# A change to a kernel

A Trainium2 kernel in Tile. Each change is traced through the code before it is run; then its result is given, and at the end why.

## The inputs

From the reference program:

~~~python
D_MODEL = 1024
BATCH = 1
SEQ = 512
DEPTH = 1
DEC_BATCH = 1
DEC_SEQ = 2048
PAST_LEN = 128
HEAD_DIM = 64
DIFF_HEADS = D_MODEL // (4 * HEAD_DIM)
DIFF_VDIM = 2 * HEAD_DIM
DIFF_WIDTH = DIFF_HEADS * DIFF_VDIM
SWA_HEADS = D_MODEL // (2 * HEAD_DIM)
SWA_KV_HEADS = SWA_HEADS // 4
SWA_GROUP = SWA_HEADS // SWA_KV_HEADS
SWA_WIDTH = SWA_HEADS * HEAD_DIM
MIX_WIDTH = DIFF_WIDTH + SWA_WIDTH
WINDOW = 128
BLOCK = 128
QBLOCK = 128
N_EXPERTS = 16
EXPERT_FF = 1024
CAPACITY_FACTOR = 2
ROPE_THETA = 10000.0
EPS = 1e-6
W_DQ = DIFF_HEADS * 2 * HEAD_DIM
W_DK = DIFF_HEADS * 2 * HEAD_DIM
W_DV = DIFF_WIDTH
W_SQ = SWA_HEADS * HEAD_DIM
W_SK = SWA_KV_HEADS * HEAD_DIM
W_SV = SWA_KV_HEADS * HEAD_DIM
IN_WIDTH = W_DQ + W_DK + W_DV + W_SQ + W_SK + W_SV
kernel_name = "hymba_diff_band_gqa_expert_choice_encoder"
_drawn_inputs = setup_inputs
def setup_inputs(seed: int = 0) -> dict:
    key = jax.random.key(seed)
    ks = jax.random.split(key, 24)
    f32 = jnp.float32
    nrm = lambda k, shape, s: jax.random.normal(k, shape, f32) * s
    gain = lambda k, shape: 1.0 + 0.05 * jax.random.normal(k, shape, f32)
    return {
        "x_prompt": nrm(ks[0], (BATCH, SEQ, D_MODEL), 1.0),
        "x_sample": nrm(ks[1], (DEC_BATCH, DEC_SEQ, D_MODEL), 1.0),
        "attn_norm": gain(ks[2], (DEPTH, D_MODEL)),
        "w_in": nrm(ks[3], (DEPTH, D_MODEL, IN_WIDTH), D_MODEL ** -0.5),
        "diff_q_norm": gain(ks[4], (DEPTH, HEAD_DIM)),
        "diff_k_norm": gain(ks[5], (DEPTH, HEAD_DIM)),
        "lambda_q1": nrm(ks[6], (DEPTH, HEAD_DIM), 0.1),
        "lambda_k1": nrm(ks[7], (DEPTH, HEAD_DIM), 0.1),
        "lambda_q2": nrm(ks[8], (DEPTH, HEAD_DIM), 0.1),
        "lambda_k2": nrm(ks[9], (DEPTH, HEAD_DIM), 0.1),
        "diff_subln": gain(ks[10], (DEPTH, DIFF_VDIM)),
        "swa_q_norm": gain(ks[11], (DEPTH, HEAD_DIM)),
        "swa_k_norm": gain(ks[12], (DEPTH, HEAD_DIM)),
        "swa_sink": nrm(ks[13], (DEPTH, SWA_HEADS), 0.5),
        "w_out": nrm(ks[14], (DEPTH, MIX_WIDTH, D_MODEL), MIX_WIDTH ** -0.5),
        "ffn_norm": gain(ks[15], (DEPTH, D_MODEL)),
        "w_router": nrm(ks[16], (DEPTH, D_MODEL, N_EXPERTS), D_MODEL ** -0.5),
        "w_gate": nrm(ks[17], (DEPTH, N_EXPERTS, D_MODEL, EXPERT_FF), D_MODEL ** -0.5),
        "w_up": nrm(ks[18], (DEPTH, N_EXPERTS, D_MODEL, EXPERT_FF), D_MODEL ** -0.5),
        "w_down": nrm(ks[19], (DEPTH, N_EXPERTS, EXPERT_FF, D_MODEL), EXPERT_FF ** -0.5),
    }
def setup_inputs(seed=0):
    import zlib
    import numpy as np
    out = dict(_drawn_inputs(seed))
    spreads = {}
    factors = {'lambda_q1': 87.24,
     'lambda_k2': 100.924,
     'swa_q_norm': 6.672,
     'swa_k_norm': 8.0,
     'swa_sink': 8.0,
     'lambda_k1': 3.313}
    for name, (base, spread) in spreads.items():
        noise = np.random.default_rng([zlib.crc32(name.encode()), seed]).standard_normal(out[name].shape)
        drawn = base * np.exp(spread * noise) if base else spread * noise
        out[name] = __import__('jax').numpy.asarray(drawn.astype(out[name].dtype))
    for name, factor in factors.items():
        out[name] = (out[name] * factor).astype(out[name].dtype)
    return out
~~~

## The kernel

This version passes the check below. Parts that the changes do not touch are left out, as marked.

~~~python
import math
from contextlib import ExitStack
import concourse.bass as bass
import concourse.tile as tile
from concourse import mybir
from concourse.masks import make_identity
F32 = mybir.dt.float32
F32R = mybir.dt.float32r
BF = mybir.dt.bfloat16
I32 = mybir.dt.int32
AF = mybir.ActivationFunctionType
OP = mybir.AluOpType
AX = mybir.AxisListType.X
PSUM = bass.MemoryType.PSUM
DRAM = bass.MemoryType.DRAM
P = 128
D = 1024
KD = D // P
HD = 64
NS, NP = 16, 4
NB = NS + NP
T = NB * P
HEADS = 4
# ... lines 24 to 27 left out
SCALE = 1.0 / math.sqrt(HD)
# ... lines 29 to 31 left out
class Plan:
    def __init__(s):
        s.ops, s.last, s.readers, s.rings = [], {}, {}, {}
    def listed(s, ring):
        return [] if ring is None else ring if isinstance(ring, list) else [ring]
    def place(s, ring):
        for name, n, key in s.listed(ring):
            s.rings.setdefault(name, []).append((key, []))
    def op(s, turn, engine, length, f, *args, r=(), w=(), ring=None):
        i = len(s.ops)
        deps = {s.last[k] for k in [*r, *w] if k in s.last}
        for k in w:
            deps |= s.readers.pop(k, set())
            s.last[k] = i
        for name, n, key in s.listed(ring):
            keys = s.rings.setdefault(name, [])
            if keys:
                deps |= set(keys[-1][1][:1])
            if len(keys) >= n:
                deps |= set(keys[-n][1])
            keys.append((key, []))
        for k in r:
            s.readers.setdefault(k, set()).add(i)
        for keys in s.rings.values():
            for key, users in keys:
                if key in r or key in w:
                    users.append(i)
        s.ops.append((engine, length, f, args, deps - {i}, turn))
        return i
    def run(s):
        n = len(s.ops)
        after = [[] for _ in range(n)]
        left = [len(o[4]) for o in s.ops]
        for i, o in enumerate(s.ops):
            for d in o[4]:
                after[d].append(i)
        free, wait, ready = {}, {}, [0.0] * n
        for i in range(n):
            if not left[i]:
                wait.setdefault(s.ops[i][0], []).append(i)
        order = []
        for _ in range(n):
            best = None
            for e, c in wait.items():
                if c:
                    t = max(free.get(e, 0.0), min(ready[i] for i in c))
                    turn, i = min((s.ops[i][5], i) for i in c if ready[i] <= t)
                    if best is None or (t, turn, i) < best[:3]:
                        best = t, turn, i, e
            t, _, i, e = best
            wait[e].remove(i)
            order.append((t, i))
            end = free[e] = t + s.ops[i][1]
            for j in after[i]:
                lat = 0.0 if s.ops[j][0] == e else 0.2 if e == "pe" else 0.1
                ready[j] = max(ready[j], end + lat)
                left[j] -= 1
                if not left[j]:
                    wait.setdefault(s.ops[j][0], []).append(j)
        for t, i in sorted(order):
            s.ops[i][2](*s.ops[i][3])
def hybrid_encoder_kernel(tc, a, out_s, out_p):
    nc = tc.nc
    ctx = ExitStack()
    def pool(stack, name, bufs=1, space=None, side=None):
        if space is DRAM:
            return stack.enter_context(tc.tile_pool(name=name, bufs=bufs, space=space))
        kw = {} if space is None else {"space": space}
        if side is not None:
            kw["side"] = side
        return stack.enter_context(tc.tile_pool(name=name, bufs=bufs, reuse_waits="tile", **kw))
    with ctx:
# ... lines 104 to 107 left out
        q_d = dram.tile([HEADS, 2, P, T], F32, name="q_d")
        k_d = dram.tile([HEADS, 2, P, T], F32, name="k_d")
# ... lines 110 to 114 left out
        rstd_all = keep.tile([P, NB], F32, name="rstd_all")
        epsx_all = keep.tile([P, NB], F32, name="epsx_all")
        attn_g = cst.tile([P, KD], F32, name="attn_g")
        ident = cst.tile([P, P], F32, name="ident")
# ... lines 119 to 121 left out
        subln8 = cst.tile([P, 2 * HD], F32, name="subln8")
# ... lines 123 to 133 left out
        def split_w(hi, lo, raw, gain=None):
            if gain is None:
                nc.scalar.activation(hi, raw, AF.Copy)
                nc.vector.tensor_sub(lo, raw, hi.bitcast(F32))
            else:
                nc.scalar.activation(hi, raw, AF.Copy, scale=gain)
                nc.vector.scalar_tensor_tensor(lo, raw, gain, hi.bitcast(F32), op0=OP.mult, op1=OP.subtract)
        def mm3(out, xh, xl, wh, wl, start, stop):
            nc.tensor.matmul(out, xh, wh, start=start, stop=False)
            nc.tensor.matmul(out, xh, wl, start=False, stop=False)
            nc.tensor.matmul(out, xl, wh, start=False, stop=stop)
        def posblk(b):
# ... lines 146 to 153 stand in the diff
            wk = pool(st, "wkA", 2)
            first = ExitStack()
            wr = pool(first, "wrA", 2, side="right")
            xtp = pool(first, "xtA", 3, side="right")
            ps = pool(st, "psA", 2, PSUM)
            ps1 = pool(st, "psA1", 1, PSUM)
            def load_xr(b):
                xr = xrp.tile([P, KD, P], F32, name="xr")
                nc.sync.dma_start(xr, a["xT"][b])
                return xr
            def x_tiles(p=None):
                return [(p or xsp).tile([P, KD, P], F32R, name=f"x{c}", bufs=1 if p else 2) for c in "hl"]
            def split_x(xr, eng=nc.vector, p=None):
                xh, xl = x_tiles(p)
                nc.scalar.activation(xh, xr, AF.Copy)
# ... lines 169 to 187 left out
            def load_cs():
                cs = []
                for i in range(2):
                    t = xtp.tile([P, NS, HD], F32, name="cs", tag="xtok")
                    nc.sync.dma_start(t, a["cos_sin"][:, i])
                    cs.append(t)
                return cs
            def load_g(name):
                return bcast_row(wk.tile([P, HD], F32, name="grow"), a[name], HD)
            def rope_table(cs, g, i, eng=nc.vector):
                gc = one.tile([P, NS, HD], F32, name=f"gc{i}")
                gs = one.tile([P, NS, HD], F32, name=f"gs{i}")
                eng.tensor_mul(gc, cs[0], g[:, None, :].to_broadcast([P, NS, HD]))
# ... lines 201 to 203 left out
            def squares(z, n):
                sq = wk.tile([P, 512], F32, name="sq")
                nc.scalar.activation(sq[:, :n], z, AF.Square)
                return sq
            def rope_1(z, G, tab, b, sq_first=True, eng=nc.gpsimd):
                n = G * HD
                if sq_first:
                    sq = squares(z, n)
                gc, gs = tab
                pb = posblk(b)
                t1 = (wk.tile([P, 512], F32, name="t1") if G == 8 else smp.tile([P, P], F32, name="t1k", bufs=2))
                t2 = wk.tile([P, 512], F32, name="t2")
                nc.vector.tensor_tensor(t1[:, :n].rearrange("p (g d) -> p g d", d=HD),
                                        z.rearrange("p (g d) -> p g d", d=HD),
                                        gc[:, pb, None, :].to_broadcast([P, G, HD]), op=OP.mult)
# ... lines 219 to 223 left out
                if not sq_first:
                    sq = squares(z, n)
                return t1, sq, G, b
            def rope_2(r):
                t1, sq, G, b = r
                n = G * HD
                ss = wk.tile([P, 8], F32, name="ss")
                nc.vector.tensor_reduce(ss[:, :G], sq[:, :n].rearrange("p (g d) -> p g d", d=HD), axis=AX, op=OP.add)
                nc.vector.tensor_scalar(ss[:, :G], ss[:, :G], 1.0 / HD, epsx_all[:, b:b + 1], op0=OP.mult, op1=OP.add)
# ... lines 233 to 237 left out
            def rope_b(r, eng=nc.vector):
                t1, f, G = r
                v = t1[:, :G * HD].rearrange("p (g d) -> p g d", d=HD)
                eng.tensor_tensor(v, v, f[:, :G, None].to_broadcast([P, G, HD]), op=OP.mult)
            def split_pairs(pk, q, n):
                for h in range(n):
                    nc.tensor.transpose(pk[:, h, :], q[:, h * P:(h + 1) * P], ident)
                hl = wk.tile([P, HEADS, 2, P], F32R, name="hl")
                nc.scalar.activation(hl[:, :n, 0, :], pk[:, :n], AF.Copy)
                nc.vector.tensor_sub(hl[:, :n, 1, :], pk[:, :n], hl[:, :n, 0, :].bitcast(F32))
                return hl
            def store_pairs(dst, q, b):
                pk = ps1.tile([P, HEADS, P], F32, name="pk", tag="pk")
                hl = split_pairs(pk, q, HEADS)
                nc.sync.dma_start(dst[:, :, :, b * P:(b + 1) * P].rearrange("h s p t -> p (h s) t"),
                                  hl.rearrange("p h s t -> p (h s) t").bitcast(F32))
            def zt(tag="z"):
                return ps.tile([P, 512], F32, name=tag, tag=tag)
            def mm_k(z, xhl, w, k, n=512):
                mm3(z, xhl[0][:, k, :], xhl[1][:, k, :], w[0][k][:, :n], w[1][k][:, :n], k == 0, k == KD - 1)
            def proj(z, xhl, w, n=512, at=None):
                for k in range(KD):
                    mm_k(z, xhl, w, k, n)
                    if at is not None:
                        at(k)
# ... lines 263 to 269 left out
            raws.append(load_w(a["w_in"][0], 1, True))
            xr[2] = load_xr(2)
            nc.vector.memset(nhalf, -0.5)
            make_identity(nc, ident)
# ... lines 274 to 279 left out
            Z, R, X = {}, {}, {}
            W = [new_w(wp0, "w0")]
            X[0] = split_x(xr[0])
            for k in range(KD):
                split_k(W[0], raws[k // 4][:, k % 4, :], k)
                if k == 1:
                    X[1] = split_x(xr[1])
            for b in range(2):
                Z[b, 0] = zt()
            for k in range(KD):
                for b in range(2):
                    mm_k(Z[b, 0], X[b], W[0], k)
# ... lines 292 to 294 left out
            raws.append(load_w(a["w_in"][1], 1, True))
            xt = load_xtok(0)
            xr[3] = load_xr(3)
            X[2] = split_x(xr[2], nc.gpsimd, xtp)
            W.append(new_w(wp1, "w1"))
            Z[2, 0] = zt("bt")
            proj(Z[2, 0], X[2], W[0])
            def rope_now(b, c):
                R[b, c] = rope_1(Z[b, c], 8, tabs[c], b, True, nc.vector)
            def norm_now(b, c):
                R[b, c] = rope_2(R[b, c])
                rope_b(R[b, c])
# ... lines 307 to 316 left out
            tabs.append(rope_table(cs, gs[1], 1))
            rope_b(R[0, 0])
            for b in range(2):
                Z[b, 1] = zt()
            for k in range(KD):
                for b in range(2):
                    mm_k(Z[b, 1], X[b], W[1], k)
# ... lines 324 to 335 left out
            X[3] = split_x(xr[3])
            xr[4] = load_xr(4)
            R[0, 1] = rope_2(R[0, 1])
            Z[2, 1] = zt("bt")
            def at_2(k):
                if k == 2:
                    store_pairs(q_d, R[2, 0][0], 2)
                    rope_b(R[0, 1])
# ... lines 344 to 346 left out
            proj(Z[2, 1], X[2], W[1], 512, at_2)
# ... lines 348 to 352 left out
            wv = new_w(wpv, "wv")
            def consts_1():
# ... lines 355 to 360 left out
                bcast_row(subln8, a["diff_subln"], 2 * HD)
                lam = one.tile([P, 4, HD], F32, name="lam", tag="misc")
                for i, n in enumerate(("q1", "k1", "q2", "k2")):
                    bcast_row(lam[:, i], a["lambda_" + n], HD)
# ... lines 365 to 375 left out
            RING = 4
            SQ, SV, SM, RK, RQ, M8, PS, PT, PO, BO = ({} for _ in range(10))
            for b in range(3, NB):
                end = b == NB - 1
                def at_q(k):
                    if b in (4, 5) and k % 2:
                        split_k(wv, raws[b - 4][:, k // 2, :], 4 * (b - 4) + k // 2)
# ... lines 383 to 387 left out
                    if k == 5:
                        rope_b(R[b - 1, 1])
                def at_k(k):
                    if k == 2:
                        store_pairs(k_d, R[b - 1, 1][0], b - 1)
                    if k == 6:
                        rope_b(R[b, 0])
                if b == 3:
                    raws = [load_w(a["w_in"][2], h, True) for h in range(2)]
                Z[b, 0] = zt()
                proj(Z[b, 0], X[b], W[0], 512, at_q)
                R[b, 0] = rope_a(Z[b, 0], 8, tabs[0], b)
                nxt = (b + 1) % NB
                X[nxt] = split_x(xr[nxt])
                if end:
                    wq = new_w(wp0, "w0")
# ... lines 404 to 410 left out
                if b + 2 < NB:
                    xt = load_xtok(b + 2)
                Z[b, 1] = zt()
                proj(Z[b, 1], X[b], W[1], 512, at_k)
                R[b, 1] = rope_a(Z[b, 1], 8, tabs[1], b)
                xr[(b + 2) % NB] = load_xr((b + 2) % NB)
                if b == NB - 3:
                    raws = [load_w(a["w_in"][3], h) for h in range(2)]
                if b == NB - 2:
                    cs = load_cs()
                    g_q, g_k = load_g("swa_q_norm"), load_g("swa_k_norm")
                if b == 8:
                    lam = consts_1()
                if b == 10:
                    consts_2(lam)
            w1 = wp1.tile([P, 2 * KD * 512], F32R, name="w1")
            t = w1[:, :2 * KD * 256].rearrange("p (s k n) -> p s k n", s=2, k=KD)
            wkv = [[t[:, s, k] for k in range(KD)] for s in range(2)]
# ... lines 429 to 436 stand in the diff
            proj(z0, X[0], wv, 512, lambda k: store_pairs(q_d, R[NB - 1, 0][0], NB - 1) if k == 7 else None)
            for k in range(KD):
                split_k(wkv, kv_raw[:, k, :], k)
            rope_b(R[NB - 1, 1])
            tab_k = rope_table(cs, g_k, 1)
            values(0, z0)
            first.close()
            smp = pool(st, "smA", 1, side="right")
            ptp = pool(st, "ptA", 2, side="right")
            mask3 = smp.tile([P, 3 * P], F32, name="mask3")
            nc.vector.memset(mask3[:, P:2 * P], 0.0)
            nc.vector.tensor_scalar(mask3[:, 0:P], jp_i, 0.0, NEG, op0=OP.is_lt, op1=OP.mult)
            nc.vector.tensor_scalar(mask3[:, 2 * P:], jp_i, 0.0, NEG, op0=OP.is_gt, op1=OP.mult)
            def store_k(b):
                t1, f, G = RK[b]
                kd = smp.tile([P, 2, 2, HD], F32, name="kd", bufs=2)
                nc.vector.tensor_tensor(kd, t1.rearrange("p (g d) -> p g d", d=HD)[:, :, None].to_broadcast([P, 2, 2, HD]),
# ... lines 454 to 469 stand in the diff
            def store_qi(b, i):
                half = [slice(r * HD, (r + 1) * HD) for r in range(2)]
                if i == 0:
                    pk = PS[b] = ps1.tile([P, HEADS, P], F32, name="pk", tag="pk")
                    for p in range(HEADS):
                        nc.tensor.transpose(pk[:, p, :], RQ[b][0][:, p * P:(p + 1) * P], ident)
                elif i == 1:
                    SQ[b] = sq2 if b % 2 else smp.tile([P, HEADS, 2, P], F32R, name="sqs", bufs=1)
                    for r in range(2):
                        nc.scalar.activation(SQ[b][half[r], :, r], PS[b][half[r]], AF.Copy)
                else:
                    qs, pk = SQ[b], PS.pop(b)
                    for r in range(2):
                        nc.vector.tensor_sub(qs[half[1 - r], :, r], pk[half[r]], qs[half[r], :, r].bitcast(F32))
                    SQ[b] = qs.rearrange("p h r t -> p (h r) t")
            def window(b):
                first, last = (0, NS - 1) if b < NS else (NS, NB - 1)
                lo_b, hi_b = max(b - 1, first), min(b + 1, last)
                return lo_b, hi_b - lo_b + 1
            def band_s(b, h):
                lo_b, nk = window(b)
                keys = slice(lo_b % RING * P, (lo_b % RING + nk) * P)
                w = nk * P
                g = h // 4
                s = PS[b, h] = ps.tile([P, 3 * P], F32, name="bs")
                nc.tensor.matmul(s[:, :w], SQ[b][:, h, :], skT[:, g, 0, keys], start=True, stop=False)
                nc.tensor.matmul(s[:, :w], SQ[b][:, h, :], skT[:, g, 1, keys], start=False, stop=True)
            def band_m(b, h):
# ... lines 498 to 500 left out
                if h == 0:
                    M8[b] = wk.tile([P, 5, 8], F32, name="m8")
                s = PS.pop((b, h))
                sm = SM[b, h] = smp.tile([P, 3 * P], F32, name="sm", bufs=7)
                nc.vector.tensor_tensor_reduce(sm[:, :w], s[:, :w], mask3[:, m0:m0 + w], scale=1.0,
                                               scalar=NEG, op0=OP.add, op1=OP.max, accum_out=M8[b][:, 4, h:h + 1])
            def band_p(b, c):
                m8 = M8[b]
                hs = slice(2 * c, 2 * c + 2)
                nc.vector.scalar_tensor_tensor(m8[:, 0, hs], m8[:, 4, hs], -SCALE, nsink[:, hs], op0=OP.mult, op1=OP.min)
                nc.vector.tensor_sub(m8[:, 1, hs], m8[:, 0, hs], nsink[:, hs])
            def band_e(b, h):
                w = window(b)[1] * P
                m8 = M8[b]
                sm = SM[b, h]
                nc.scalar.activation(sm[:, :w], sm[:, :w], AF.Exp, bias=m8[:, 0, h:h + 1], scale=SCALE,
                                     accum_out=m8[:, 2, h:h + 1])
                if h % 2:
                    nc.scalar.activation(m8[:, 1, h - 1:h + 1], m8[:, 1, h - 1:h + 1], AF.Exp)
            def band_n(b, c):
                m8 = M8[b]
                hs = slice(2 * c, 2 * c + 2)
                nc.vector.tensor_add(m8[:, 2, hs], m8[:, 2, hs], m8[:, 1, hs])
                nc.vector.reciprocal(m8[:, 3, hs], m8[:, 2, hs])
# ... lines 525 to 528 left out
            def band_t(b, h):
                nk = window(b)[1]
                p = PS[b, h] = ps.tile([P, 3, P], F32, name="bt")
                sm = SM.pop((b, h))
                for j in range(nk):
                    nc.tensor.transpose(p[:, j, :], sm[:, j * P:(j + 1) * P], ident)
            def band_h(b, h):
# ... lines 536 to 539 left out
                nc.scalar.activation(PT[b, c][:, 0, :nk, i], PS[b, h][:, :nk], AF.Copy)
            def band_l(b, h):
# ... lines 542 to 544 left out
                nc.vector.tensor_sub(pt[:, 1, :nk, i], PS.pop((b, h))[:, :nk], pt[:, 0, :nk, i].bitcast(F32))
            def band_v(b, c):
                lo_b, nk = window(b)
                g = c // 2
                pt = PT.pop((b, c))
                if c % 2 == 0:
                    PO[b, g] = ps1.tile([P, 2, 2, P], F32, name="po", tag="po")
# ... lines 552 to 555 left out
                                         start=(n == 0), stop=(n == 2 * nk - 1))
                        n += 1
            def band_o(b, g, i):
                po = PO[b, g].rearrange("p c i t -> p (c i) t")
                if i == 0:
                    o = BO[b, g] = wk.tile([P, 4, P], F32, name="bo", tag="vv" if b < NB - 1 else "t2")
                    nc.scalar.activation(o[:HD], po[HD:], AF.Copy)
                elif i == 1:
                    o = BO[b, g]
                    nc.vector.tensor_add(o[:HD], o[:HD], po[:HD])
                else:
                    nc.gpsimd.dma_start(so_d[g * 4 * HD:(g + 1) * 4 * HD, b * P:(b + 1) * P].rearrange("(i d) t -> d i t", d=HD),
                                        BO[b, g][:HD])
            def kv_post(b, z):
                r1 = rope_1(z[:, :128], 2, tab_k, b, False)
                v = smp.tile([P, 2, 2, HD], F32R, name="sv", bufs=5)
                zv = z[:, 128:256].rearrange("p (g d) -> p g d", g=2)
                nc.scalar.activation(v[:, :, 0], zv, AF.Copy, scale=rstd_all[:, b:b + 1])
                return r1, v, zv
            def kv_post2(b, r1, v, zv):
                nc.vector.scalar_tensor_tensor(v[:, :, 1], zv, rstd_all[:, b:b + 1], v[:, :, 0].bitcast(F32),
                                               op0=OP.mult, op1=OP.subtract)
                SV[b] = v.rearrange("p g s d -> p g (s d)")
# ... lines 579 to 584 stand in the diff
                k = slice(2 * i, 2 * i + 2)
                xh, xl = X[b]
                nc.scalar.activation(xh[:, k], xr[b][:, k], AF.Copy)
                nc.gpsimd.tensor_sub(xl[:, k], xr[b][:, k], xh[:, k].bitcast(F32))
            events = []
            clock = [0]
            def at(dt, f, *args):
                events.append((clock[0] + dt, len(events), f, args))
            def tick(dt):
                clock[0] += dt
                while True:
                    due = [e for e in events if e[2] is not None and e[0] <= clock[0]]
                    if not due:
                        return
                    e = min(due, key=lambda e: e[:2])
                    events[e[1]] = (e[0], e[1], None, None)
                    e[2](*e[3])
            def part_k(b):
                zk = zt()
                proj(zk[:, :256], X[b], wkv, 256, lambda k: tick(1))
                kv = kv_post(b, zk)
                at(3, kv_post2, b, *kv)
                at(14, store_k, b)
                at(22, store_k2, b)
            def part_q(b):
                z = zt()
# ... lines 611 to 622 stand in the diff
                pm = [(b, i, "m") for i in (h - 1, h)]
                m8 = (b, "m8", c)
                ops = [(1, "pe", 0.32, [("q", b)], [s], ("bs", 2, s), band_s, h),
                       (1, "dve", 0.47, [s], [m], [("sm", 7, m)] + ([("m8", 2, (b, "m8"))] if h == 0 else []), band_m, h)]
                if odd:
                    ops += [(1, "dve", 0.15, pm, [m8], None, band_p, c),
                            (3, "act", 0.5, [m8], pm[:1], None, band_e, h - 1),
                            (7, "act", 0.6, [m8], pm[1:], None, band_e, h),
                            (11, "dve", 0.15, pm, [m8], None, band_n, c),
                            (11, "pool", 0.55, [m8], pm[:1], None, band_d, h - 1),
                            (11, "pool", 0.55, [m8], pm[1:], None, band_d, h)]
                ops += [(30, "pe", 0.33, [m], [t], ("bt", 2, t), band_t, h),
                        (30, "act", 0.45, [t], [pt], None if odd else ("pt", 2, pt), band_h, h),
                        (30, "dve", 0.47, [t], [pt], None, band_l, h)]
                if odd:
                    ops.append((38, "pe", 0.66, [pt], [po], ("po", 1, po) if c % 2 == 0 else None, band_v, c))
                if h % 4 == 3:
                    ops += [(40, e, d, [po], [o], r, band_o, g, i) for i, (e, d, r) in enumerate(
                        (("act", 0.55, ("vv" if b < NB - 1 else "t2", 2, o)), ("dve", 0.6, None), ("pool", 1.1, None)))]
                return ops
            def band(b):
                for h in range(8):
# ... lines 645 to 660 stand in the diff
            store_pairs(k_d, R[NB - 1, 1][0], NB - 1)
            for i in range(4):
                next_x(1, i)
            part_k(0)
            xr[2] = load_xr(2)
            for b in range(1, NB):
                if b + 2 < NB:
                    xr[b + 2] = load_xr(b + 2)
                if b + 1 < NB:
                    for i in range(4):
                        at(4 + 8 * i, next_x, b + 1, i)
                if b >= 2:
# ... lines 673 to 679 stand in the diff
        kp1 = pool(stay, "kC1")
        kp0 = pool(stay, "kC0")
        mxp = pool(stay, "mxD", 2)
        with ExitStack() as st:
            qp = pool(st, "qC", 2)
            pp = pool(st, "pC", 2)
            vp = pool(st, "vC", 2)
            wk = pool(st, "wkC", 6)
            pss = pool(st, "psC", 3, PSUM)
# ... lines 689 to 696 stand in the diff
                load_k(k, k_d[h, :, :, :NS * P].rearrange("s (c d) t -> d c s t", d=HD))
                keys[h] = k
            def load_values(h):
                v = vp.tile([P, NS, P], F32, name="vd")
                nc.sync.dma_start(v, v_d[:NS * P, h * P:(h + 1) * P].rearrange("(b p) d -> p b d", p=P))
                values[h] = v
            def load_queries(h, i):
                q = queries[h, i] = qp.tile([P, 2, 4 * P], F32R, name="qd")
                for s in range(2):
                    nc.sync.dma_start(q[s * HD:(s + 1) * HD].bitcast(F32),
                                      q_d[h, s, :, 4 * i * P:4 * (i + 1) * P].rearrange("(c d) t -> d c t", d=HD))
            def load_prompt(h):
                t = pp.tile([P, 6, NP * P], F32R, name="ph")
                k = t[:, :4].rearrange("p (c s) n -> p c s n", c=2)
                load_k(k, k_d[h, :, :, NS * P:].rearrange("s (c d) t -> d c s t", d=HD))
                for s in range(2):
                    nc.sync.dma_start(t[s * HD:(s + 1) * HD, 4:].bitcast(F32),
                                      q_d[h, s, :, NS * P:].rearrange("(c d) t -> d c t", d=HD))
# ... lines 715 to 718 left out
            class Unit:
# ... lines 720 to 725 left out
                def values(u, kb):
                    return values[u.h][:, kb, :]
# ... lines 728 to 744 left out
                def exp(u, j):
# ... lines 746 to 751 left out
                    nc.scalar.activation(u.pr[c][:, half * 1024:(half + 1) * 1024], u.S.pop(j), AF.Exp,
# ... lines 753 to 770 left out
                def t(u, g):
                    u.pt = ps1.tile([P, 4, P], F32, name="cpt")
                    for j in range(4):
                        kb = 4 * g + j
                        nc.tensor.transpose(u.pt[:, j, :], u.pr[0][:, kb * P:(kb + 1) * P], ident)
                def tc(u, g):
                    if g == 0:
                        u.aT = pp.tile([P, u.nb, P], F32, name="aT", bufs=2)
                    nc.scalar.activation(u.aT[:, 4 * g:4 * g + 4, :], u.pt, AF.Copy)
                def pv(u, g):
                    if g == 0:
                        u.po = ps1.tile([P, 512], F32, name="cpo")[:, :P]
                    for j in range(4):
                        kb = 4 * g + j
                        nc.tensor.matmul(u.po, u.aT[:, kb, :], u.values(kb), start=(kb == 0), stop=(kb == u.nb - 1))
                def fin(u, i):
# ... lines 787 to 789 left out
                    elif i == 1:
# ... lines 791 to 793 left out
                    elif i == 2:
                        nc.vector.tensor_scalar(u.ss[:, 1:2], u.ss[:, 0:1], 1.0 / P, EPS, op0=OP.mult, op1=OP.add)
                    elif i == 3:
# ... lines 797 to 802 left out
                def plan(u, pl):
                    k, q = ("k", u.h), ("q", u.h, u.i // 4)
                    op = lambda kind, *a, **kw: pl.op(u.n + TURN[kind], *a, **kw)
                    s, m, p, r = ([(u, x, j) for j in range(4)] for x in "smpr")
                    for c in range(2):
                        for j in range(2 * c, 2 * c + 2):
                            op(f"q{j}", "pe", 0.87, u.q, j, r=[k, q], w=[s[j]], ring=("s", 3, s[j]))
                            op(f"m{j}", "dve", 1.15 + 0.25 * (j % 2), u.m, j, r=[s[j]] + m[:j], w=[m[j]])
                        for j in range(2 * c, 2 * c + 2):
                            op(f"e{j}", "act", 1.1, u.exp, j, r=[s[j], m[2 * c], m[2 * c + 1]] + p[:j], w=[p[j]],
                               ring=None if j % 2 else (f"p{c}", 3 - c, p[j]))
# ... lines 814 to 818 left out
                def plan_out(u, op, v, p):
                    t, a, o, f = (u, "t"), (u, "a"), (u, "o"), (u, "f")
                    for g in range(u.nb // 4):
                        op(f"t{g}", "pe", 0.44, u.t, g, r=p[:1] if g == 0 else p[:2], w=[t], ring=("t", 1, t))
                        op(f"a{g}", "act", 0.5, u.tc, g, r=[t], w=[(a, g)], ring=None if g else ("a", 2, (a, g)))
                        op(f"o{g}", "pe", 0.87, u.pv, g, r=[(a, g), (a, 0), v], w=[o], ring=None if g else ("o", 1, o))
                    for i, (e, d) in enumerate((("dve", 0.27), ("act", 0.3), ("dve", 0.13), ("pool", 0.5), ("dve", 0.27))):
                        op("f", e, d, u.fin, i, r=[o] if i == 0 else [], w=[f])
                    late = u.h == HEADS - 1 and u.i >= u.nb - 4
                    op("f", "pool" if late else "sp", 1.1 if late else 0.1, u.store, late, r=[f], w=[("st", u.n)])
            class Prompt(Unit):
# ... lines 830 to 840 left out
                def values(u, kb):
                    return prompts[u.h][2][:, kb, :]
# ... lines 843 to 848 left out
                def start(u):
                    u.q()
                    u.m()
                    at(2, u.exp)
                    at(3, u.ratio)
                    for i in range(2):
                        at(3, u.combine_p, i)
                    at(11, u.t, 0)
                    at(11, u.tc, 0)
                    at(12, u.pv, 0)
                    for i, dt in enumerate((12, 12, 14, 14, 16)):
                        at(dt, u.fin, i)
                    at(16, u.store, False)
# ... lines 862 to 867 left out
            def split_wo_h(c, h, k):
                if h == k == 0:
                    new_wo(c)
                nc.scalar.activation(wo[c][:, 0, 4 * h + k], wo_raw[c, h][:, k * 512:(k + 1) * 512], AF.Copy)
# ... lines 872 to 874 left out
            def load_mx(b):
                tok = slice(b * P, (b + 1) * P)
                mix = mxp.tile([P, 512], F32, name="mix")
                nc.sync.dma_start(mix, do_d[tok, :])
                mixT = mxp.tile([P, 4, P], F32, name="mixT")
                nc.sync.dma_start(mixT, so_d[:, tok].rearrange("(k p) t -> p k t", p=P))
# ... lines 881 to 890 left out
            def first_t():
                MT[0] = mt_tiles()
                first["t"] = ps1.tile([P, 4, P], F32, name="cpt")
                for k in range(4):
                    nc.tensor.transpose(first["t"][:, k, :], MX[0][0][:, k * P:(k + 1) * P], ident)
            def first_split(i):
                src = first["t"] if i < 2 else MX[0][1]
                hi, lo = (t[:, i // 2 * 4:i // 2 * 4 + 4] for t in MT[0])
                if i % 2 == 0:
                    nc.scalar.activation(hi, src, AF.Copy)
# ... lines 901 to 908 left out
            H, N2, NT_, MT, MX, RT, first = ({} for _ in range(7))
            wo, wo_raw = {}, {}
            TURN = dict(a0=-0.01, a1=-0.49, a2=0.61, a3=0.45, c=-1.42, e0=2.6, e1=2.66, e2=-0.18, e3=-0.49, f=-0.45, m0=0.03, m1=-3.4, m2=3.71, m3=1.29, o0=3.18, o1=1.34, o2=7.13, o3=1.53, q0=0.59, q1=1.65, q2=1.38, q3=-2.66, r=-0.28, t0=2.07, t1=-1.63, t2=1.25, t3=0.21, v=0.48)
            pl = Plan()
            def plan_queries(h, i):
                pl.op(-1, "load", 2, load_queries, h, i, w=[("q", h, i)], ring=("qd", 2, ("q", h, i)))
            def plan_keys(h):
                pl.op(-1, "load", 20, load_keys, h, w=[("k", h)], ring=(f"kd{h % 2}", 1, ("k", h)))
            def plan_values(h):
                pl.op(-1, "load", 5, load_values, h, w=[("v", h)], ring=("vd", 2, ("v", h)))
            stream = [(h, i) for h in range(HEADS) for i in range(NS // 4)]
            plan_queries(*stream.pop(0))
            plan_keys(0)
            plan_values(0)
            plan_queries(*stream.pop(0))
            plan_keys(1)
            late = NS * (HEADS - 1)
            for h in range(HEADS):
                for i in range(NS):
                    if h * NS + i == late + NS - 3:
                        pl.op(-1, "load", 2, first_mx, w=["mx"], r=[("st", late + j) for j in range(4)])
                        pl.op(late + NS - 4, "pe", 0.44, first_t, r=["mx"], w=["mt"], ring=("t", 1, "mt"))
                        for j, (e, d) in enumerate((("act", 0.5), ("dve", 0.6), ("act", 0.6), ("pool", 1.25))):
                            pl.op(late + NS - 4, e, d, first_split, j, r=["mx", "mt"] + [("ms", j - 1)] * (j % 2), w=[("ms", j)])
                    Unit(h * NS + i, h, i).plan(pl)
                    if i % 4 == 3 and stream:
                        plan_queries(*stream.pop(0))
                    if i == 3 and h + 1 < HEADS:
# ... lines 937 to 939 left out
            for c in range(2):
                for h in range(2):
                    raw = ("wr", c, h)
                    pl.op(-1, "load", 3, load_wo, c, h, w=[raw], ring=("wr", 2, raw))
                    for k in range(0 if c else 4):
                        hi, n = ("wh", h, k), late + 4 + 4 * h + k
                        pl.op(n, "act", 0.6, split_wo_h, c, h, k, r=[raw, ("wh", 0, 0)], w=[hi], ring=None if h + k else ("kd0", 1, hi))
                        pl.op(n, "pool", 1.25, split_wo_l, c, h, k, nc.gpsimd, r=[raw, hi], w=[("wl", h, k)])
            for k in range(KD):
                pl.op(late + NS + 8, "pe", 0.64, first_out, k, r=[("wl", 1, 3), ("ms", 3 if k > 3 else 1)], w=["out"],
                      ring=None if k else ("s", 3, "out"))
            pl.op(late + NS + 8, "dve", 0.6, first_add, r=["out", "mx"])
            pl.run()
        affs = keep.tile([P, NS, E], F32, name="affs")
        affp = keep.tile([P, NP, E], F32, name="affp")
        slots = keep.tile([P, NS, E], F32, name="slots")
# ... lines 956 to 962 left out
        def choose(aff, slot, nb, C, nm):
# ... lines 964 to 975 left out
            for i in range(30 // bits):
# ... lines 977 to 994 left out
                with nc.allow_low_precision(reason="sums of at most seven equal powers of two are exact"):
# ... lines 996 to 1002 left out
            with nc.allow_low_precision(reason="sums of at most sixteen ones are exact"):
# ... lines 1004 to 1040 left out
        def w_load():
            if loaded[0] < len(chunks):
                key, src = chunks[loaded[0]]
                raw = wrw.tile([P, 2048], F32, name="wraw")
                nc.sync.dma_start(raw, src)
                raws.append((key, raw))
                loaded[0] += 1
        def w_split(part=None):
            if raws:
                key, raw = raws[0]
                if not part:
                    split[key] = [wsp.tile([P, 2048], F32R, name=f"w{c}") for c in ("hi", "lo")]
                hi, lo = split[key]
                if part is None:
                    split_w(hi, lo, raw)
                else:
                    cs = slice(part * 512, (part + 1) * 512)
                    nc.scalar.activation(hi[:, cs], raw[:, cs], AF.Copy)
                    nc.gpsimd.tensor_sub(lo[:, cs], raw[:, cs], hi[:, cs].bitcast(F32))
                if part is None or part == 3:
                    raws.pop(0)
# ... lines 1062 to 1105 left out
        X = []
        for e in range(E):
            x = Exp()
            x.e = e
            X.append(x)
# ... lines 1111 to 1118 left out
        with ExitStack() as st:
            wp = pool(st, "wD")
            wk = pool(st, "wkD", 2)
            ps = pss = ps1 = pool(st, "psD", 1, PSUM)
# ... lines 1123 to 1129 left out
            def split_m(mx):
                hi, lo = mt_tiles()
                pt = ps.tile([P, 4, P], F32, name="cpt")
                for k in range(4):
                    nc.tensor.transpose(pt[:, k, :], mx[0][:, k * P:(k + 1) * P], ident)
                split_w(hi[:, :4], lo[:, :4], pt)
                nc.scalar.activation(hi[:, 4:], mx[1], AF.Copy)
                nc.gpsimd.tensor_sub(lo[:, 4:], mx[1], hi[:, 4:].bitcast(F32))
                return hi, lo
            def slow(b):
                return NS <= b < NB - 1
            def split_n(b):
                src = N2[b]
                pt = ps.tile([P, KD, P], F32, name="dpt")
                for k in range(KD):
                    nc.tensor.transpose(pt[:, k, :], src[:, k * P:(k + 1) * P], ident)
# ... lines 1146 to 1160 left out
            def norm2(b):
# ... lines 1162 to 1169 left out
                if slow(b):
                    nc.scalar.activation(n2, h, AF.Copy, scale=s[:, 2:3])
# ... lines 1172 to 1176 left out
            def router(b, pr=None):
                nh, nl = NT_[b]
                pr = small_ps() if pr is None else pr
                for j, n in enumerate((nh, nl)):
# ... lines 1181 to 1184 left out
                nc.scalar.activation(lt, pr[:2 * E, :P], AF.Copy)
                RT[b] = pr, lt
            def router_2(b):
                out, n2d, r, aff = where(b)
                pr, lt = RT.pop(b)
                nc.tensor.transpose(pr[:, P:P + 2 * E], lt, ident[:2 * E, :2 * E])
# ... lines 1191 to 1208 left out
            def slot():
                if gens:
                    try:
                        next(gens[0])
                    except StopIteration:
                        gens.pop(0)
# ... lines 1215 to 1274 left out
        with ExitStack() as st:
# ... lines 1276 to 1299 left out
            def turn(x, k):
# ... lines 1301 to 1522 left out
~~~

## The check

Each version is built for the chip and then run in the instruction-level simulator with its race detector on. The run must end, and the outputs must be finite and agree with the reference within bounds. A version can fail by a data race, a semaphore race, a deadlock, NaN or inf, wrong values, a read of memory that it has not written, or a refusal by the build. The simulator fills memory that was never written with NaN and refuses most reads of bytes that still belong to an earlier tile. Tile gives a tile its slot at its first write; tiles of one tag take their slots in the order in which the code first writes them, while other ready work may be reordered; a deadlock over slots is found when the kernel is built.

## Change 1, to the kernel above

~~~diff
--- before.py
+++ after.py
@@ -146,8 +146,8 @@
             return b if b < NS else b - NS
         with ExitStack() as st:
             wp1 = pool(st, "wA1")
+            wp0 = pool(st, "wA0")
             wpv = pool(st, "wAv")
-            wp0 = pool(st, "wA0")
             xrp = pool(st, "xrA", 2)
             xsp = pool(st, "xsA", 2)
             one = pool(st, "oneA", 1)
@@ -429,8 +429,8 @@
             n = 4 * (RING + 2) * P
             skT = w1[:, 2 * KD * 256:2 * KD * 256 + n].rearrange("p (g s t) -> p g s t", g=2, s=2)
             sq2 = w1[:, 2 * KD * 256 + n:].rearrange("p (h r t) -> p h r t", h=HEADS, r=2)
-            def values(b, z):
-                v = wk.tile([P, 512], F32, name="vv", tag="vv")
+            def values(b, z, tag="vv"):
+                v = wk.tile([P, 512], F32, name="vv", tag=tag)
                 nc.scalar.activation(v, z, AF.Copy, scale=rstd_all[:, b:b + 1])
                 nc.sync.dma_start(v_d[b * P:(b + 1) * P, :], v)
             z0 = zt("bt")
@@ -454,16 +454,22 @@
                                         f[:, :G, None, None].to_broadcast([P, 2, 2, HD]), op=OP.mult)
                 RK[b] = kd
             def store_k2(b):
-                pk = ps1.tile([P, HEADS, P], F32, name="pk", tag="pk")
-                for g in range(2):
-                    nc.tensor.transpose(pk[:, g, :], RK[b][:, g].rearrange("p r d -> p (r d)"), ident)
+                for i in range(3):
+                    store_ki(b, i)
+            def store_ki(b, i):
                 sl = b % RING
                 tok = slice(sl * P, (sl + 1) * P)
-                nc.scalar.activation(skT[:, :, 0, tok], pk[:, :2], AF.Copy)
-                nc.vector.tensor_sub(skT[:, :, 1, tok], pk[:, :2], skT[:, :, 0, tok].bitcast(F32))
-                if sl < 2:
-                    nc.sync.dma_start(skT[:, :, :, (sl + RING) * P:(sl + RING + 1) * P].bitcast(F32),
-                                      skT[:, :, :, tok].bitcast(F32))
+                if i == 0:
+                    pk = PS[b, "k"] = ps1.tile([P, HEADS, P], F32, name="pk", tag="pk")
+                    for g in range(2):
+                        nc.tensor.transpose(pk[:, g, :], RK[b][:, g].rearrange("p r d -> p (r d)"), ident)
+                elif i == 1:
+                    nc.scalar.activation(skT[:, :, 0, tok], PS[b, "k"][:, :2], AF.Copy)
+                else:
+                    nc.vector.tensor_sub(skT[:, :, 1, tok], PS.pop((b, "k"))[:, :2], skT[:, :, 0, tok].bitcast(F32))
+                    if sl < 2:
+                        nc.sync.dma_start(skT[:, :, :, (sl + RING) * P:(sl + RING + 1) * P].bitcast(F32),
+                                          skT[:, :, :, tok].bitcast(F32))
             def store_q(b):
                 for i in range(3):
                     store_qi(b, i)
@@ -579,6 +585,8 @@
                 RK[b] = rope_2(r1)
             def rope_q(b, r1):
                 RQ[b] = rope_2(r1)
+            def rope_q2(b):
+                rope_b(RQ[b], nc.gpsimd)
             def next_x(b, i):
                 if i == 0:
                     X[b] = x_tiles()
@@ -611,12 +619,19 @@
                 proj(z, X[b], wq, 512, lambda k: tick(2))
                 r1 = rope_1(z, 8, tab_q, b, False)
                 at(10, rope_q, b, r1)
-                at(14, lambda: rope_b(RQ[b], nc.gpsimd))
+                at(14, rope_q2, b)
                 at(34, store_q, b)
             def part_v(b):
                 z = zt()
                 proj(z, X[b], wv, 512, lambda k: tick(2))
                 values(b, z)
+            def late_v(b, k):
+                if k == 0:
+                    PS[b, "v"] = zt()
+                if k < KD:
+                    mm_k(PS[b, "v"], X[b], wv, k)
+                else:
+                    values(b, PS.pop((b, "v")), "sq")
             def band_ops(b, h):
                 c, g, odd = h // 2, h // 4, h % 2
                 s, m, t, pt, po, o = (b, h, "s"), (b, h, "m"), (b, h, "t"), (b, c, "pt"), (b, g, "po"), (b, g, "o")
@@ -645,16 +660,37 @@
                     for dt, _, _, _, _, _, f, *args in band_ops(b, h):
                         at(5 * h + dt, f, b, *args)
             def drain():
-                left = {(f, args) for _, _, f, args in events if f is not None}
-                ops = [(40 * b + 5 * h + op[0], b, h, op) for b in range(NB - 3, NB) for h in range(8) for op in band_ops(b, h)]
+                left = {(f, args[:1] if f is rope_q else args) for _, _, f, args in events if f is not None}
+                y, z = NB - 2, NB - 1
+                others = {(store_q, (y,)), (store_q, (z,)), (store_k2, (z,)), (rope_q, (z,)), (rope_q2, (z,))}
+                ops = [(40 * b + 5 * h + op[0], b, h, op) for b in range(NB - 4, NB) for h in range(8) for op in band_ops(b, h)]
+                known = {(op[3][6], (op[1], *op[3][7:])) for op in ops}
+                assert left - known == others, left - known
+                turn = {f: args for _, _, f, args in events if f is rope_q}
                 pl = Plan()
-                for i, (e, d) in enumerate((("pe", 0.45), ("act", 1.0), ("dve", 1.1))):
-                    pl.op(0, e, d, store_qi, NB - 1, i, w=[("q", NB - 1)])
-                for _, b, h, (_, e, d, r, w, ring, f, *args) in sorted(ops, key=lambda op: op[0]):
-                    if b > NB - 3 or (f, (b, *args)) in left:
-                        pl.op(8 * b + h, e, d, f, b, *args, r=[*r, (b, "m8")], w=w, ring=ring)
-                    else:
+                todo = [(40 * b - 22 + 0.1 * i, -1, [e, d, [("rq", b)], [("q", b)],
+                         (("pk", 1, (b, "pk")) if i == 0 else (f"sq{b % 2}", 1, ("q", b)) if i == 1 else None), store_qi, b, i])
+                        for b in (y, z) for i, (e, d) in enumerate((("pe", 0.45), ("act", 1.0), ("dve", 1.1)))]
+                todo += [(40 * z - 50 + 0.1 * i, -1, [e, d, [], [("k", z)], ("pk", 1, (z, "pk2")) if i == 0 else None, store_ki, z, i])
+                         for i, (e, d) in enumerate((("pe", 0.25), ("act", 0.6), ("dve", 0.6)))]
+                todo += [(40 * z - 46, -1, ["dve", 0.9, [], [("rq", z)], None, rope_q, *turn[rope_q]]),
+                         (40 * z - 45, -1, ["pool", 1.6, [], [("rq", z)], None, rope_q2, z])]
+                for b in (y, z):
+                    for k in range(KD + 1):
+                        todo.append((40 * z, 1000 + k, ["act" if k == KD else "pe", 0.69, [("rq", z)] if k == KD else [], [("lv", b)], None, late_v, b, k]))
+                for t, b, h, (_, e, d, r, w, ring, f, *args) in ops:
+                    r = [*r, (b, "m8")] + ([("k", z)] if f is band_s and b >= y else [])
+                    skip = b < y and (f, (b, *args)) not in left
+                    todo.append((t, 8 * b + h, [e, d, r, w, ring, None if skip else f, b, *args]))
+                for b in (NB - 4, NB - 3):
+                    pl.place((f"sq{b % 2}", 1, ("q", b)))
+                for _, n, (e, d, r, w, ring, f, *args) in sorted(todo, key=lambda op: op[0]):
+                    if f is None:
                         pl.place(ring)
+                        continue
+                    if f in (store_qi, store_ki):
+                        r = [*r, (args[0], "pk" if f is store_qi else "pk2")]
+                    pl.op(n, e, d, f, *args, r=r, w=w, ring=ring)
                 pl.run()
                 events.clear()
             part_q(0)
@@ -673,7 +709,8 @@
                     band(b - 2)
                 part_k(b)
                 part_q(b)
-                part_v(b)
+                if b < NB - 2:
+                    part_v(b)
             drain()
         wrw = pool(ctx, "wrE", 2, side="right")
         stay = ExitStack()
@@ -689,8 +726,8 @@
             ps1 = pool(st, "psC1", 1, PSUM)
             keys, values, queries, prompts = {}, {}, {}, {}
             def load_k(t, src):
-                for r in range(2):
-                    for c in range(2):
+                for c in range(2):
+                    for r in range(2):
                         nc.sync.dma_start(t[r * HD:(r + 1) * HD, c].bitcast(F32), src[:, c])
             def load_keys(h):
                 k = (kp1 if h % 2 else kp0).tile([P, 2, 2, NS * P], F32R, name="kd")
~~~

### Trace

1. The diff, hunk by hunk.
 - Pool order: `wp0` is opened before `wpv`; SBUF addresses only.
 - `values` takes a `tag` in `wk`.
 - `store_k2` becomes three `store_ki` parts, with the pk tile carried in `PS[b, "k"]`.
 - `rope_q2` is a named function; `late_v` is new (tag `z` in PSUM, tag `sq` in `wk`, DRAM `v_d`).
 - `drain` plans blocks 16 to 19 plus leftover q, k and v work.
 - The main loop omits `part_v(b)` for b = 18 and 19.
 - `load_k` swaps its two loops.

2. Pool order and `load_k`. The three weight pools keep their tiles, and only their addresses permute. `load_k` issues the same four (r, c) transfers to disjoint quarters of `t`. Both close here.

3. `store_ki`. `PS[b, "k"]` is set at i == 0, read at 1 and popped at 2. The key (b, "k") cannot collide with `PS[b]` or (b, h) for integer h. The work and engines are the old ones: PE transposes, ACT copy, DVE subtract, then the DMA for `sl < 2`. Called through `store_k2` it emits the old sequence.

4. The clock. `tick` is what emits queued events. `part_k` advances it by 8 × 1 = 8, `part_q` by 8 × 2 = 16, `part_v` by 16. `part_q(0)` and `part_k(0)` give 24, so iteration b starts at 40b − 16 while `part_v` runs. First trips: b = 1 starts at 24, b = 2 at 64. b = 18 starts at 704. Without `part_v(18)`, iteration 19 starts at 704 + 8 + 16 = 728 instead of 744, and `drain` starts at 752.

5. Does the assertion in `drain` hold at 752? `part_q(18)` ends at 728: `rope_q` 738 and `rope_q2` 742 are emitted, `store_q(18)` at 762 is left. `part_k(19)` ends at 736: `kv_post2` 739 and `store_k` 750 are emitted, `store_k2(19)` at 758 is left. `part_q(19)` leaves `rope_q` 762, `rope_q2` 766 and `store_q` 786. Band 15 was queued at 664 and ends at 664 + 35 + 40 = 739. Bands 16 and 17 are within `known`. The remainder equals `others`, so the assertion passes.

6. Is X[19] complete when read, with iteration 19 sixteen ticks early? `at(4 + 8 * i, next_x, b + 1, i)` at 704 gives 708, 716, 724, 732. Part 3 writes chunks 6 and 7 at 732, which the tick after k = 3 of `part_k(19)` reaches. `mm_k` for k = 6 comes later in the code, so the bytes are written first. X[18] stays live for `late_v`; `xsp` has two slots per name and no X[20] follows. This closes.

7. Do band events keep their slots? `band_m(17, 0)` is now emitted at 729. The seven-slot `sm` ring gives it the slot of (16, 1), whose `band_t` is emitted at 704 + 5 + 30 = 739. Could this be a cycle? `band_t(16, 1)` needs its exponentials, M8[16] and a `bt` slot from (15, 7); none depends on `band_m(17, 0)`. Other ready work may be reordered, so the slot wait can be met. No cycle shows.

8. Does each early band read keys that have been written? `band(17)` is queued at 728, and its first op is `(1, "pe", ..., band_s, h)`: `band_s(17, 0)` is emitted at 729. `window(17)` gives first 16, last 19, hence lo_b = 16 and nk = 3: key blocks 16, 17, 18. `keys = slice(lo_b % RING * P, ...)` is slots 0, 1, 2 of `skT`; slot 2 must hold block 18.

9. Who writes slot 2, and when? `part_k(18)` finishes its projection at 712, then `at(22, store_k2, b)` gives 734. `tick` takes the smallest (time, number) that is due, and `part_k(19)` ticks by one, so 729 is emitted before 734. At that point slot 2 still holds block 14, written by `store_k2(14)`. Previously iteration 19 began at 744, `band_s(17, 0)` came at 745, and the store at 734 preceded it.

10. Does anything else order the two? `store_k(18)` at 726 only writes `kd`. The `("k", z)` dependency in `drain` concerns block 19 and bands 18 and 19; `band_s(17, 0)` has already been emitted at 729, before `drain`. Tile derives dependencies from traced order, so the read sees the earlier write by block 14, and the block 18 write waits as a write after read. It is therefore neither a race nor an unwritten read: slot 2 holds finite, old keys in the same `skT` tile. For h = 1 the read is at 734, equal to the store, but the store has the smaller event number and goes first. Only head 0 of block 17 is stale.

11. Is the stale part visible? Block 17 is the second prompt block, and the slot 2 columns fill its right band third, which is partly unmasked. `swa_q_norm` is scaled by 6.672 and `swa_k_norm` by 8, so scores vary by tens and the softmax is sharp. Sample keys from block 14 replace block 18's in deciding winners, while `band_v` uses block 18's values. Many of 128 query rows for that head change by order one.

12. Is `drain` otherwise consistent? `store_qi(18)` sorts at 698, `store_ki(19)` at 710, `rope_q` at 714, `store_qi(19)` at 738: the single pk slot is taken in that order. `sq1` for block 19 waits on the remaining `band_s(17, 5..7)` at 706 to 716. `band_s(18, 0)` at 721 follows the q and k parts.

13. `late_v`: its `z` slots come from zk(19) and z(19), whose readers `kv_post2(19)` and `rope_1` are already emitted. The `sq` tile taken last waits on `rope_q(19)` through `("rq", z)`. ACT reads PSUM and writes an fp32 SBUF tile, which is legal per the Trainium skill's PSUM page. No other fault shows.

14. Weighing. The assertion, the ring order and the early X read all close. The removed `part_v(18)` also removed 16 ticks that kept `store_k2(18)` ahead of `band_s(17, 0)`. This swap is fixed in the emitted order, so it occurs on every schedule, and it yields finite but wrong attention for one head of block 17. The forecast is a mismatch with the reference.

Verdict before the run: it gives wrong values (chance of passing: 6 in 100).

### Result

The version deadlocked.

~~~text
DeadlockException: Deadlock detected!
Tile sm_7740 (needed by I-7741, InstCustomDveAnt from kernel.py::511) is waiting for a slot of tag 'sm' (without tag= or offset=, a tile's tag is its name) of pool 'smA' (bufs=7); all of that tag's slots are held by sm_7564, sm_7598, sm_7610, sm_7643, sm_7653, sm_7698, sm_7713.
If the tiles on a line above must be live at the same time, raise bufs= for their tag or give some of them another tag.
  line 1555, in kernel: with tile.TileContext(nc) as tc:
~~~

## Trying a fix

The message says that sm_7740 cannot be written while seven 'sm' tiles are held. Without part_v(18), band(17) is queued at 728, only 24 ticks after band(16). Instruction counts between the names fit (16,4), (17,0), (16,5), (17,1), (16,6), (17,2), (16,7) as holders and (17,3), emitted at 744, as the waiter. It needs band_t(16,4), due at 754, so inside drain. There band_v(16,1), turn 131, precedes it, turn 132. That band_v needs band_l(16,3), emitted at 749 behind the blocked band_m; engine order likely closes the cycle. The line `if b < NB - 2:` sets it off. A repair must restore the 16 ticks. An eighth sm slot would leave the stale keys of steps 8 to 10.

~~~diff
--- before.py
+++ after.py
@@ -663,5 +663,5 @@
                 left = {(f, args[:1] if f is rope_q else args) for _, _, f, args in events if f is not None}
                 y, z = NB - 2, NB - 1
-                others = {(store_q, (y,)), (store_q, (z,)), (store_k2, (z,)), (rope_q, (z,)), (rope_q2, (z,))}
+                others = {(store_q, (z,)), (store_k2, (z,)), (rope_q, (z,)), (rope_q2, (z,))}
                 ops = [(40 * b + 5 * h + op[0], b, h, op) for b in range(NB - 4, NB) for h in range(8) for op in band_ops(b, h)]
                 known = {(op[3][6], (op[1], *op[3][7:])) for op in ops}
@@ -671,5 +671,5 @@
                 todo = [(40 * b - 22 + 0.1 * i, -1, [e, d, [("rq", b)], [("q", b)],
                          (("pk", 1, (b, "pk")) if i == 0 else (f"sq{b % 2}", 1, ("q", b)) if i == 1 else None), store_qi, b, i])
-                        for b in (y, z) for i, (e, d) in enumerate((("pe", 0.45), ("act", 1.0), ("dve", 1.1)))]
+                        for b in (z,) for i, (e, d) in enumerate((("pe", 0.45), ("act", 1.0), ("dve", 1.1)))]
                 todo += [(40 * z - 50 + 0.1 * i, -1, [e, d, [], [("k", z)], ("pk", 1, (z, "pk2")) if i == 0 else None, store_ki, z, i])
                          for i, (e, d) in enumerate((("pe", 0.25), ("act", 0.6), ("dve", 0.6)))]
@@ -712,4 +712,6 @@
                 if b < NB - 2:
                     part_v(b)
+                elif b == NB - 2:
+                    tick(2 * KD)
             drain()
         wrw = pool(ctx, "wrE", 2, side="right")
~~~

Band 17 is queued at 744 again, after store_k2(18) at 734, and drain starts at 768. Six sm tiles are then live, so no earlier write waits for the plan. store_q(18) fires at 762, so it leaves both the expected set and the plan; store_k2(19) at 774, rope_q at 778, rope_q2 at 782 and store_q(19) at 802 remain. The risk is an unmodelled slot wait around late_v; the planned rings look consistent, so passing is likely. Chance of passing: 80 in 100.

The patched version passed the check.

The run confirms that the patch lets the build finish and the outputs agree; it was not run on a chip. The patch cures the fault for the check. It gives up planning `store_q(18)` in `drain`. Block 18's last 16 ticks now pass with no value projection among them; change 1 had moved that projection into `drain`, and the patch leaves it there. "A repair must restore the 16 ticks" is too strong: delaying band 17 alone also restores the spacing. The id counts lean on left-out lines; the `band_v` edge and each hunk alone are unproven.

## Why change 1 failed

The rule behind the message: a tag may have no more open tiles in code order than `bufs`, unless a release later in the code can be ordered ahead. `5 * h + 1` against `5 * h + 30`, with bands 40 ticks apart, kept at most six open; the ticks of `part_v(18)` kept that spacing. Starts at 704 and 728 open eight at 735 and nine at 740. Which edge held the needed release back is inferred.

On a chip. The build stops while the instructions are being ordered, so no program exists and nothing reaches a chip.

The trace in hindsight. Step 7 looked at this ring and closed it. It traced one request, `band_m(17, 0)`, and gave it "the slot of (16, 1)". Seven requests back is (15,6), whose `band_t` was at 724, so that request was harmless. The next ones were never counted; "other ready work may be reordered" was taken to cover any excess.

No step counted `sv` either: `kv_post(19)` at 736 comes before `band_v(15, 3)` at 737, so six blocks, 14 to 19, are open against five in code order. The message does not name that tag, and the patched version moves the request back to 752. "No other fault shows" in step 13 and "the ring order" in step 14 repeat the error of step 7.

Step 12 called `drain` consistent, yet its `40 * b + 5 * h + op[0]` spaces bands 16 and 17 by 40 where the code had emitted them 24 apart.

Steps 8 to 10 hold by the code: `band_s(17, 0)` at 729 precedes `store_k2(18)` at 734. That second fault was not run, because the build stopped first. The patched version lacks it, with the read at 745. Step 11's size of error is unmeasured, and the ranking should have put a build failure first.

To carry over. When a change removes work that advances an emission clock, recount for each pool tag how many tiles lie between first write and last use across neighbouring bands, and compare the peak with `bufs`, rather than testing one request. Where the peak is above `bufs`, ask for each such request whether the release that it needs can be ordered ahead of it; it is a deadlock only where that cannot be.
